# A change to a kernel

A Trainium2 kernel in raw Bass. Each change is traced through the code before it is run; then its result is given, and at the end why.

## The inputs

From the reference program:

~~~python
D_MODEL = 1024
BATCH = 1
SEQ = 512
DEPTH = 1
DEC_BATCH = 8
DEC_SEQ = 4
PAST_LEN = 256
PAGE_SIZE = 128
HEAD_DIM = 64
N_HEADS = 12
ATTN_WIDTH = N_HEADS * HEAD_DIM
CONV_CH = D_MODEL - ATTN_WIDTH
CONV_GROUPS = CONV_CH // HEAD_DIM
CONV_WIDTH = 31
IN_COLS = 3 * ATTN_WIDTH + 2 * CONV_CH
DILATIONS = ((128, 1), (512, 4), (2048, 16))
MAX_WINDOW = 2048
BAND_BLOCK = 128
ROPE_THETA = 10000.0
ATTN_SCALE = HEAD_DIM ** -0.5
NEG_INF = -1e30
N_KEYS = 128
N_EXPERTS = N_KEYS * N_KEYS
PEER_HEADS = 8
PEER_TOPK = 16
D_QUERY = 256
HALF_Q = D_QUERY // 2
PEER_CHUNK = 256
RMS_EPS = 1e-6
LN_EPS = 1e-5
kernel_name = 'hymba_conformer_dilated_peer_step'
_drawn_inputs = setup_inputs
def setup_inputs(seed: int = 0) -> dict:
    key = jax.random.key(seed)
    ks = jax.random.split(key, 20)
    w_buf = min(MAX_WINDOW, PAST_LEN)
    def nrm(k, shape, s):
        return s * jax.random.normal(k, shape, jnp.float32)
    return {
        'x_prompt': nrm(ks[0], (BATCH, SEQ, D_MODEL), 1.0),
        'x_sample': nrm(ks[1], (DEC_BATCH, DEC_SEQ, D_MODEL), 1.0),
        'cache_k': nrm(ks[2], (DEPTH, DEC_BATCH, w_buf, N_HEADS, HEAD_DIM), 1.0),
        'cache_v': nrm(ks[3], (DEPTH, DEC_BATCH, w_buf, N_HEADS, HEAD_DIM), 1.0),
        'state_conv': nrm(ks[4], (DEPTH, DEC_BATCH, CONV_WIDTH - 1, CONV_CH), 0.5),
        'norm1_g': 1.0 + nrm(ks[5], (DEPTH, D_MODEL), 0.01),
        'w_in': nrm(ks[6], (DEPTH, D_MODEL, IN_COLS), D_MODEL ** -0.5),
        'conv_w': nrm(ks[7], (DEPTH, CONV_WIDTH, CONV_CH), CONV_WIDTH ** -0.5),
        'conv_b': nrm(ks[8], (DEPTH, CONV_CH), 0.01),
        'conv_ln_g': 1.0 + nrm(ks[9], (DEPTH, CONV_CH), 0.01),
        'conv_ln_b': nrm(ks[10], (DEPTH, CONV_CH), 0.01),
        'w_out': nrm(ks[11], (DEPTH, D_MODEL, D_MODEL), D_MODEL ** -0.5),
        'norm2_g': 1.0 + nrm(ks[12], (DEPTH, D_MODEL), 0.01),
        'w_query': nrm(ks[13], (DEPTH, D_MODEL, PEER_HEADS * D_QUERY), D_MODEL ** -0.5),
        'sub_keys1': nrm(ks[14], (DEPTH, N_KEYS, HALF_Q), HALF_Q ** -0.5),
        'sub_keys2': nrm(ks[15], (DEPTH, N_KEYS, HALF_Q), HALF_Q ** -0.5),
        'expert_u': nrm(ks[16], (DEPTH, N_EXPERTS, D_MODEL), D_MODEL ** -0.5),
        'expert_v': nrm(ks[17], (DEPTH, N_EXPERTS, D_MODEL), 0.5),
        'final_g': 1.0 + nrm(ks[18], (D_MODEL,), 0.01),
    }
def setup_inputs(seed=0):
    import zlib
    import numpy as np
    out = dict(_drawn_inputs(seed))
    spreads = {}
    factors = {'norm1_g': 3.192,
     'conv_ln_g': 71.48,
     'conv_ln_b': 69.843,
     'final_g': 190.852,
     'conv_b': 4.051,
     'norm2_g': 22.762}
    for name, (base, spread) in spreads.items():
        noise = np.random.default_rng([zlib.crc32(name.encode()), seed]).standard_normal(out[name].shape)
        drawn = base * np.exp(spread * noise) if base else spread * noise
        out[name] = __import__('jax').numpy.asarray(drawn.astype(out[name].dtype))
    for name, factor in factors.items():
        out[name] = (out[name] * factor).astype(out[name].dtype)
    return out
~~~

## The kernel

This version passes the check below. Parts that the changes do not touch are left out, as marked.

~~~python
from contextlib import ExitStack
import numpy as np
import concourse.bass as bass
from concourse import mybir
F32 = mybir.dt.float32
F32R = mybir.dt.float32r
BF16 = mybir.dt.bfloat16
U32 = mybir.dt.uint32
ALU = mybir.AluOpType
ACT = mybir.ActivationFunctionType
AX_X = mybir.AxisListType.X
P = 128
D = 1024
KT = D // P
SEQ = 512
DEC_B, DEC_T = 8, 4
NS = DEC_B * DEC_T
T = SEQ + NS
HT = T // 2
TILES = 5
ROWS = [P] * 4 + [NS]
HD, NH = 64, 12
AW = NH * HD
PAIRS = NH // 2
CH = D - AW
TAPS = 31
PAST = 256
CB = 256
NCB = (3 * AW + 2 * CH) // CB
# ... lines 30 to 32 left out
SCALE = HD ** -0.5
RMS_EPS, LN_EPS = 1e-6, 1e-5
DILATIONS = ((128, 1), (512, 4), (2048, 16))
PH, TOPK, NK = 8, 16, 128
SLOTS = PH * TOPK
CPP = 16
PARTS = NK // CPP
CG = 4
# ... lines 41 to 74 stand in the diff
    starts = {n + sum(UNITS[gg][:k]): w + k for k in range(len(UNITS[gg]))}
    out, at, led, done = [], 0, 0, 0
    def lead(upto):
        nonlocal led
        while led < min(upto, count):
            if n + led in starts:
                out.append(("s", starts[n + led]))
# ... lines 82 to 96 stand in the diff
    out = []
    for gg in range(GROUPS):
# ... lines 99 to 101 left out
    half = HD // 2
# ... lines 103 to 133 left out
def spread(ap, shape):
    return ap.to_broadcast(shape)
def project(nc, d, s):
    with ExitStack() as ctx:
        sb = lambda n, sh, dt=F32: ctx.enter_context(nc.sbuf_tensor(n, sh, dt))
        sem = lambda n: ctx.enter_context(nc.semaphore(n))
# ... lines 140 to 154 left out
        proj_ps = [ctx.enter_context(nc.psum_tensor(f"proj{b}", [P, 512], F32)) for b in range(4)]
        turn_ps = [ctx.enter_context(nc.psum_tensor(f"turn{b}", [P, 512], F32)) for b in range(4)]
        ident_in = sem("ident_in")
        x0_in, x_in, tab_in, hist_in = sem("x0_in"), sem("x_in"), sem("tab_in"), sem("hist_in")
        w_loaded = [sem(f"w_in{n}") for n in range(NCB)]
        squared, meaned, rooted, rstd_ready = sem("squared"), sem("meaned"), sem("rooted"), sem("rstd_ready")
        xg_ready = sem("xg_ready")
        xtok_in = [sem(f"xtok_in{b}") for b in range(2)]
        block_done, evacuated = sem("block_done"), sem("evacuated")
        rot_ready, cos_ready, roped = sem("rot_ready"), sem("cos_ready"), sem("roped")
        g_ready = sem("g_ready")
        turned, turn_read = sem("turned"), sem("turn_read")
        kept_stored, k_stored, v_stored, g_stored = (sem(x + "_stored") for x in ("kept", "k", "v", "g"))
# ... lines 168 to 171 left out
        ident, qT, kT, v, gp, gs = s.ident, s.qT, s.kT, s.v, s.gp, s.gs
        @block.sync
        def _(sp):
            sp.dma_start(g1[:], d.g1).then_inc(tab_in, 16)
            sp.dma_start(xT[:, :, cols(0)], d.xT[:, :, cols(0)]).then_inc(x0_in, 16)
            for n in range(NCB):
                sp.dma_start(w[:, n], d.w_in[n]).then_inc(w_loaded[n], 16)
                if n == 1:
                    sp.dma_start(xT[:, :, P:T], d.xT[:, :, P:T]).then_inc(x_in, 16)
            sp.dma_start(gs[:, :, :, 0:TAPS - 1], d.state).then_inc(hist_in, 16)
            sp.dma_start(d.out_cs[:, 0:TAPS - 1 - DEC_T], d.state_rows[:, DEC_T:TAPS - 1]).then_inc(kept_stored, 16)
            for i in range(TILES):
# ... lines 184 to 186 left out
                sp.wait_ge(evacuated, NCB * i + 9)
# ... lines 188 to 200 left out
        def _(act):
# ... lines 202 to 303 left out
        def _(pe):
            def turn(i):
# ... lines 306 to 308 left out
                for b in range(4):
# ... lines 310 to 318 left out
                    ins.then_inc(turned, 1)
            for i in range(TILES):
                pe.wait_ge(xg_ready, 1 if i == 0 else 2)
                for n in range(NCB):
                    u = NCB * i + n
                    if i == 0:
                        pe.wait_ge(w_loaded[n], 16)
                    if u >= 4:
                        pe.wait_ge(evacuated, u - 3)
                    for k in range(KT):
                        ins = pe.matmul(proj_ps[u % 4][0:ROWS[i], 0:CB], xT[:, k, cols(i)], w[:, n, k],
# ... lines 330 to 334 left out
def mix(nc, d, s):
# ... lines 336 to 341 left out
    def rows(u):
        return P if u < UP else SROWS
    with ExitStack() as ctx:
        sb = lambda n, sh, dt=F32: ctx.enter_context(nc.sbuf_tensor(n, sh, dt))
        sem = lambda n: ctx.enter_context(nc.semaphore(n))
# ... lines 347 to 378 left out
        turned, copied, summed, normed = sem("turned"), sem("copied"), sem("summed"), sem("normed")
# ... lines 380 to 383 left out
        gained, biased, sig_ready, gated = sem("gained"), sem("biased"), sem("sig_ready"), sem("gated")
        g_turned, g_taken = sem("g_turned"), sem("g_taken")
        block = ctx.enter_context(nc.Block())
        ident, qT, kT, v, gp, gs, catT = s.ident, s.qT, s.kT, s.v, s.gp, s.gs, s.catT
# ... lines 388 to 444 left out
            def weigh(u):
                i, h = units[u]
                pe.wait_ge(copied, u + 1)
                if u >= 2:
                    pe.wait_ge(normed, u - 1)
                if u < UP:
                    for q in range(i + 1):
                        ins = pe.matmul(o_ps[u % 2][:, 0:HD], prT[:, u % 3, q * P:(q + 1) * P],
                                        v[:, q, h * HD:(h + 1) * HD], start=(q == 0), stop=(q == i))
                else:
                    for j in range(PAIRS):
                        for q in range(3):
                            m = P if q < 2 else NS
                            val = cv[:, h % RING, q, j * P:(j + 1) * P] if q < 2 else v[0:NS, 4, j * P:(j + 1) * P]
                            c = q * SROWS + 8 * j
                            ins = pe.matmul(o_ps[u % 2][:, 8 * j:8 * j + 8], val, prT[0:m, u % 3, c:c + 8],
                                            start=(q == 0), stop=(q == 2))
                ins.then_inc(summed, 1)
# ... lines 463 to 506 left out
            def copy(u):
                act.wait_ge(turned, u + 1)
                if u >= 3:
                    act.wait_ge(summed, u - 2)
                if u < UP:
                    n = keys(u)
                    nc.scalar.copy(prT[:, u % 3, 0:n], t_ps[u % 2][:, 0:n]).then_inc(copied, 1)
                else:
                    nc.scalar.copy(prT[:, u % 3, 0:2 * SROWS], t_ps[u % 2][:, 0:2 * SROWS])
                    nc.scalar.copy(prT[0:NS, u % 3, 2 * SROWS:3 * SROWS],
                                   t_ps[u % 2][0:NS, 2 * SROWS:3 * SROWS]).then_inc(copied, 1)
# ... lines 518 to 638 left out
def over(nc, stack, name, name_r, shape):
    at = -(-nc.sbuf_base // 32) * 32
    return (stack.enter_context(nc.sbuf_tensor(name, shape, F32)),
            nc.alloc_sbuf_tensor_at(name_r, shape, F32R, offset=at))
def wait(eng, sem, value):
    if not (isinstance(value, int) and value <= 0):
        eng.wait_ge(sem, value)
def choose(nc, d, s):
    with ExitStack() as ctx:
        sb = lambda n, sh, dt=F32: ctx.enter_context(nc.sbuf_tensor(n, sh, dt))
        sem = lambda n: ctx.enter_context(nc.semaphore(n))
        wo = sb("wo", [P, KT, D])
# ... lines 651 to 656 stand in the diff
        keysT = sb("keysT", [P, 2, NK])
        qh = sb("qh", [P, 4, T])
# ... lines 659 to 668 left out
        tops = sb("tops", [P, TILES, PH, TOPK])
        ef = sb("ef", [P, 2, TILES, PH, TOPK])
# ... lines 671 to 674 left out
        banks = [ctx.enter_context(nc.psum_tensor(f"bank{b}", [P, 512], F32)) for b in range(8)]
        wo_in, x_in, g2_in, keys_in, iota_in = sem("wo_in"), sem("x1_in"), sem("g2_in"), sem("keys_in"), sem("iota_in")
# ... lines 677 to 683 stand in the diff
        split_ready, hit_ready, picked, decoded = sem("split_ready"), sem("hit_ready"), sem("picked"), sem("decoded")
        shifted, gate_exp, gate_sum, gate_inv, gates = (sem(x) for x in ("shifted", "gate_exp", "gate_sum",
                                                                          "gate_inv", "gates"))
        first_half_done, tops_kept, sub_ready = sem("first_half_done"), sem("tops_kept"), sem("sub_ready")
# ... lines 688 to 693 stand in the diff
        def _(sp):
            sp.dma_start(wo[:], d.w_out).then_inc(wo_in, 16)
# ... lines 696 to 701 stand in the diff
                for b in range(4):
                    wait(sp, q_done, 4 * it + b - 3)
# ... lines 704 to 713 left out
        def _(pe):
# ... lines 715 to 779 left out
        def _(act):
            for i in range(TILES):
                r = ROWS[i]
# ... lines 783 to 788 stand in the diff
                nc.scalar.activation(rt[0:r, i:i + 1], ss[0:r, i:i + 1], ACT.Sqrt).then_inc(rooted, 1)
                act.wait_ge(inverted, i + 1)
                nc.scalar.activation(xr[0:r, i % 2], x1[0:r, i], ACT.Copy, scale=rt[0:r, i:i + 1]).then_inc(scaled, 1)
# ... lines 792 to 816 left out
        def _(pool):
# ... lines 818 to 828 left out
            def pick(it, hh):
                n = 2 * it + hh
                for half in range(2):
                    for part, (lo, hi, r) in enumerate(((0, 4, P), (4, 5, NS))):
                        pool.wait_ge(hit_ready, 4 * n + 2 * half + part + 1)
                        for i in range(lo, hi):
                            key = keyf[0:r, hh, half, i].rearrange("p (o k) -> p o k", o=1)
# ... lines 836 to 851 left out
            pick(PH // 2 - 1, 1)
# ... lines 853 to 859 stand in the diff
                for n in range(2):
                    dve.wait_ge(x_turned, 2 * i + n + 1)
                    g = g2[:, 4 * n:4 * n + 4].rearrange("p (k o) -> p k o", o=1)
# ... lines 863 to 868 stand in the diff
                    dve.wait_ge(outed, 2 * i + n + 1)
                    nc.vector.tensor_tensor(x1[0:r, i, n * 512:(n + 1) * 512], x1[0:r, i, n * 512:(n + 1) * 512],
                                            banks[2 * (i % 2) + n][0:r], ALU.add).then_inc(added, 1)
# ... lines 872 to 879 left out
            def search(it, hh, i):
# ... lines 881 to 887 left out
                key = [i16[0:r, hh, i, half] for half in range(2)]
# ... lines 889 to 983 left out
            for lo, hi, r in parts:
                nc.vector.tensor_reduce(gsum[0:r, lo:hi], tops[0:r, lo:hi], AX_X, ALU.add).then_inc(gate_sum, 1)
# ... lines 986 to 988 left out
            for n, (lo, hi, r) in enumerate(parts):
                dve.wait_ge(gate_inv, n + 1)
                for i in range(lo, hi):
# ... lines 992 to 997 stand in the diff
                nc.vector.tensor_copy(dst[:, SEQ:T], banks[3][:, n * NS:(n + 1) * NS]).then_inc(slot_taken, 1)
            dve.wait_ge(slot_taken, 3)
            nc.vector.tensor_copy(w3[:, 0], wf[:]).then_inc(w_step, 1)
            dve.wait_ge(w_step, 1)
            nc.vector.tensor_tensor(rest[:], wf[:], w3[:, 0], ALU.subtract).then_inc(w_step, 1)
            dve.wait_ge(w_step, 2)
            nc.vector.tensor_copy(w3[:, 1], rest[:]).then_inc(w_step, 1)
            dve.wait_ge(w_step, 3)
            nc.vector.tensor_tensor(w3[:, 2], rest[:], w3[:, 1], ALU.subtract).then_inc(w_step, 1)
def experts(nc, d, s):
# ... lines 1008 to 1029 stand in the diff
        iota_in, consts = sem("iota_in"), sem("consts")
        a_done, acted, gated = sem("a_done"), sem("acted"), sem("gated")
        v_done, y_added = sem("v_done"), sem("y_added")
# ... lines 1033 to 1035 left out
        h_rounded, h_split = sem("h_rounded"), sem("h_split")
# ... lines 1037 to 1059 stand in the diff
                part, gg = before(part, gg)
            if c == CG:
# ... lines 1062 to 1066 left out
        def _(sp):
# ... lines 1068 to 1083 stand in the diff
                        load_v(*before(part, gg), *at) if at[0] < VS else load_v(part, gg, 0)
            load_u(0, 0, 0)
            run_parts(sp, group)
            for m in range(1, VS):
# ... lines 1088 to 1119 stand in the diff
                m, w = BPP * part + n, unit_of[n]
# ... lines 1121 to 1123 left out
                wait(pe, built, m - 1)
# ... lines 1125 to 1129 left out
            for what, n in build_steps():
# ... lines 1131 to 1138 stand in the diff
                        weigh(*before(part, gg), *at)
                    if what == "b":
# ... lines 1141 to 1148 stand in the diff
                part, gg, c, q = chunk(part, gg, c)
                act.wait_ge(u_in[c % 2], 16 * (2 * (GROUPS * part + gg) + c // 2 + 1))
                nc.scalar.copy(u_high[:, c % 2], u[:, c % 2]).then_inc(u_rounded, 1)
# ... lines 1152 to 1170 stand in the diff
                        gelu(part, gg, *at)
                    if what == "p":
# ... lines 1173 to 1183 stand in the diff
        def _(pool):
            def low(part, whole, high, rounded, value):
                pool.wait_ge(rounded, value)
                return nc.gpsimd.tensor_tensor(part, whole, high.bitcast(F32), ALU.subtract)
            def split_u(part, gg, c):
                part, gg, c, q = chunk(part, gg, c)
                low(u_low[:, c % 2], u[:, c % 2], u_high[:, c % 2], u_rounded, q + 1).then_inc(u_split, 1)
# ... lines 1191 to 1203 stand in the diff
                        split_p(part, gg, *at)
# ... lines 1205 to 1234 stand in the diff
                dve.wait_ge(consts, 1)
                nc.vector.tensor_tensor(eq2[:, :, 0:n], count_c[:, :, 0:n], spread(key, [P, CPP, n]), ALU.is_equal
                                        ).then_inc(eq_ready, 1)
# ... lines 1238 to 1244 stand in the diff
                if w == UPP - 1:
                    nc.vector.tensor_scalar(e2T[:], e2T[:], -float(CPP), None, ALU.add).then_inc(moved, 1)
# ... lines 1247 to 1286 stand in the diff
        sem = lambda n: ctx.enter_context(nc.semaphore(n))
        x1 = sb("x1_back", [P, TILES, D])
# ... lines 1289 to 1293 left out
        x_in, g_in = sem("x_in"), sem("g_in")
# ... lines 1295 to 1301 stand in the diff
            sp.dma_start(x1[0:NS, 4], d.x1[SEQ:T]).then_inc(x_in, 16)
            sp.dma_start(gf[:], spread(d.gf, [P, D])).then_inc(g_in, 16)
            for i in range(TILES):
                sp.wait_ge(done, i + 1)
                sp.dma_start(d.out_y[i * P:i * P + ROWS[i]], xo[0:ROWS[i], i]).then_inc(stored, 16)
# ... lines 1307 to 1313 stand in the diff
                    for j in range(4):
                        ins = pe.transpose(banks[q % 4][0:ROWS[i], j * P:(j + 1) * P], yT[:, 4 * n + j, cols(i)],
                                           ident[:])
                    ins.then_inc(turned, 1)
        @block.scalar
        def _(act):
# ... lines 1320 to 1329 left out
        def _(dve):
            dve.wait_ge(x_in, 32)
            dve.wait_ge(g_in, 16)
            def gain(i):
                r = ROWS[i]
                dve.wait_ge(scaled, i + 1)
                nc.vector.tensor_tensor(xo[0:r, i], xo[0:r, i], gf[0:r], ALU.mult).then_inc(done, 1)
            for i in range(TILES):
# ... lines 1338 to 1344 stand in the diff
                nc.vector.tensor_scalar(ss[0:r, i:i + 1], ss[0:r, i:i + 1], 1.0 / D, RMS_EPS, ALU.mult, ALU.add
# ... lines 1346 to 1354 left out
def build(nc, d):
    with ExitStack() as ctx:
        def kept(stack, name, shape, dt=F32):
            return stack.enter_context(nc.sbuf_tensor(name, shape, dt))
# ... lines 1359 to 1369 left out
        s["h2T"], s["h_low"] = over(nc, ctx, "h2T", "h_low", [P, KT, T])
# ... lines 1371 to 1377 stand in the diff
           conv_ln_g, conv_ln_b, w_out, norm2_g, w_query, sub_keys1, sub_keys2,
# ... lines 1379 to 1385 left out
    given = {
# ... lines 1387 to 1405 left out
        "w_q": c(f(w_query)[0].reshape(KT, P, 2 * PH, P).transpose(2, 1, 0, 3)),
# ... lines 1407 to 1412 stand in the diff
    outs = {
# ... lines 1414 to 1425 left out
    d["x1"] = nc.dram_tensor("x1_kept", (T, D), F32, kind="Internal").ap()
# ... lines 1427 to 1434 left out
~~~

## The check

Each version is built for the chip and then run in the instruction-level simulator with its race detector on. The run must end, and the outputs must be finite and agree with the reference within bounds. A version can fail by a data race, a semaphore race, a deadlock, NaN or inf, wrong values, a read of memory that it has not written, or a refusal by the build. The simulator fills memory that was never written with NaN and refuses most reads of bytes that still belong to an earlier tile.

## Change 1, to the kernel above

~~~diff
--- before.py
+++ after.py
@@ -41,34 +41,48 @@
 GROUPS = CPP // CG
 NG = PARTS * GROUPS
 TB = 8
-BPP = T // TB
-UNITS = ((4, 4), (5, 5, 5, 5), (5, 5, 5, 5), (5, 5, 5, 5))
+DT = T - P
+BPP = DT // TB
+UNITS = ((4, 4), (4, 4, 4, 3), (4, 4, 4, 3), (4, 4, 3, 3))
 UPP = sum(len(g) for g in UNITS)
 UT_MAX = max(max(g) for g in UNITS) * TB
 HOTS = 4
+LEAD = 2
 VS = 4
 VC = D // VS
+PPH = PARTS // 2
+FPP = SLOTS // PPH
+FPG = FPP // GROUPS
+ROW_BUFS = 4
+assert FPP % ROW_BUFS == 0
 assert sum(map(sum, UNITS)) == BPP and UPP % 2 == 0 and BPP % HOTS == 0
-def group_steps(gg, build, weigh, last=False):
+def group_steps(gg, build, weigh, last=False, fetch=None):
     heavy = []
     for c in range(CG):
         if not (last and c == CG - 1):
             heavy.append(("u", c + 1))
-        heavy.append(("a", c, 0))
+        heavy.append(("a", c))
         if c or weigh:
-            heavy.append(("p", c - 1, 1))
-        heavy += [("a", c, 1), ("p", c, 0)]
+            heavy.append(("p", c - 1))
         if weigh:
             lo, hi = (c, c + 1) if gg else (2 * c, 2 * c + 2) if c < 2 else (VS, VS)
             for m in range(lo, hi):
                 heavy.append(("w", m + 1))
-                heavy += [("v", m * KT // VS + k, z) for k in range(KT // VS) for z in range(2)]
+                heavy += [("v", m * KT // VS + k) for k in range(KT // VS)]
     if not weigh:
         heavy.append(("w", VS))
+    if fetch is not None:
+        tasks = [i for i, x in enumerate(heavy) if x[0] in "av"]
+        for j in reversed(range(FPG)):
+            heavy.insert(tasks[(j + 1) * len(tasks) // FPG - 1] + 1, ("d", FPG * gg + j))
+        if gg == 0:
+            heavy.insert(0, ("i",))
+        if gg == GROUPS - 1 and fetch == 0:
+            heavy.append(("c",))
     if not build:
         return heavy
     cost = {"a": 2, "v": 1}
-    skip = 0 if gg else 1 + max([i for i, x in enumerate(heavy) if x[0] == "v"], default=2)
+    skip = 0 if gg else 1 + max([i for i, x in enumerate(heavy) if x[0] == "v"], default=1)
     total = sum(cost.get(x[0], 0) for x in heavy[skip:])
     n, w = sum(map(sum, UNITS[:gg])), sum(map(len, UNITS[:gg]))
     count = sum(UNITS[gg])
@@ -82,15 +96,17 @@
             out.append(("h", n + led))
             led += 1
     for i, step in enumerate(heavy):
-        out.append(step)
+        now = 0
         if i >= skip:
             at += cost.get(step[0], 0)
-            while done < count and done * total < count * at:
-                lead(done + 3)
-                out.append(("b", n + done))
-                done += 1
+            now = max(0, -(-count * at // total) - done)
+            if now:
+                lead(done + now + LEAD)
         elif step[0] in "av":
-            lead(2)
+            lead(LEAD)
+        out.append(step)
+        out += [("b", done + n + k) for k in range(now)]
+        done += now
     assert done == count and led == count
     return out
 def build_steps():
@@ -651,6 +667,7 @@
         x1 = sb("x1", [P, TILES, D])
         xr = sb("xr", [P, 2, D])
         g2 = sb("g2", [P, KT])
+        g2_row = sb("g2_row", [P, D])
         ss = sb("ss2", [P, TILES])
         rt = sb("rt2", [P, TILES])
         wq = sb("wq", [P, 4, KT, P])
@@ -677,7 +694,7 @@
         wq_in = [sem(f"wq_in{b}") for b in range(4)]
         outed, added, squared, meaned = sem("outed"), sem("added"), sem("squared"), sem("meaned")
         rooted, inverted, scaled = sem("rooted"), sem("inverted"), sem("scaled")
-        x_turned, h_taken = sem("x_turned"), sem("h_taken")
+        x_turned, h_taken, h0_ready = sem("x_turned"), sem("h_taken"), sem("h0_ready")
         x1_stored = sem("x1_stored")
         q_done, q_taken, s_done, s_taken = sem("q_done"), sem("q_taken"), sem("s_done"), sem("s_taken")
         half_step, cand_ready, top_step = sem("half_step"), sem("cand_ready"), sem("top_step")
@@ -688,6 +705,7 @@
         slot_turned, slot_taken, w_step = sem("slot_turned"), sem("slot_taken"), sem("w_step")
         block = ctx.enter_context(nc.Block())
         ident, catT, h2T, e1T, e2T, w3 = s.ident, s.catT, s.h2T, s.e1T, s.e2T, s.w3
+        h0, row_f, w0 = s.h0, s.row_f, s.w0
         HALVES = 10
         TOPS = 5
         @block.sync
@@ -696,6 +714,7 @@
             sp.dma_start(x1[:, 0:4], d.x[0:SEQ].rearrange("(i p) n -> p i n", p=P)).then_inc(x_in, 16)
             sp.dma_start(x1[0:NS, 4], d.x[SEQ:T]).then_inc(x_in, 16)
             sp.dma_start(g2[:], d.g2).then_inc(g2_in, 16)
+            sp.dma_start(g2_row[:], spread(d.g2_row, [P, D])).then_inc(g2_in, 16)
             sp.dma_start(keysT[:], d.keysT).then_inc(keys_in, 16)
             sp.dma_start(iota[:], d.iota[:, 0:TOPK]).then_inc(iota_in, 16)
             def load(it):
@@ -783,6 +802,8 @@
                 act.wait_ge(added, 2 * (i + 1))
                 if i >= 2:
                     act.wait_ge(x_turned, 2 * (i - 1))
+                if i == 2:
+                    act.wait_ge(h0_ready, 1)
                 nc.scalar.activation(xr[0:r, i % 2], x1[0:r, i], ACT.Square, accum_out=ss[0:r, i:i + 1]
                                      ).then_inc(squared, 1)
                 act.wait_ge(meaned, i + 1)
@@ -853,7 +874,7 @@
         @block.vector
         def _(dve):
             dve.wait_ge(x_in, 32)
-            dve.wait_ge(g2_in, 16)
+            dve.wait_ge(g2_in, 32)
             dve.wait_ge(iota_in, 16)
             def take(i):
                 r = ROWS[i]
@@ -863,6 +884,8 @@
                     nc.vector.tensor_tensor(h2T[:, 4 * n:4 * n + 4, cols(i)],
                                             banks[4 + 2 * (i % 2) + n][:, 0:4 * r].rearrange("p (k t) -> p k t", t=r),
                                             spread(g, [P, 4, r]), ALU.mult).then_inc(h_taken, 1)
+                if i == 0:
+                    nc.vector.tensor_tensor(h0[:], xr[:, 0], g2_row[:], ALU.mult).then_inc(h0_ready, 1)
             for i in range(TILES):
                 r = ROWS[i]
                 for n in range(2):
@@ -992,6 +1015,12 @@
                     inv = gsum[0:r, i].rearrange("p (h o) -> p h o", o=1)
                     ins = nc.vector.tensor_tensor(tops[0:r, i], tops[0:r, i], spread(inv, [r, PH, TOPK]), ALU.mult)
                 ins.then_inc(gates, 1)
+            dve.wait_ge(decoded, 4 * PH)
+            flat = lambda x: x.rearrange("p h k -> p (h k)")
+            nc.vector.scalar_tensor_tensor(out=row_f[:], in0=flat(ef[:, 0, 0]), scalar=float(NK),
+                                           in1=flat(ef[:, 1, 0]), op0=ALU.mult, op1=ALU.add)
+            dve.wait_ge(gates, 1)
+            nc.vector.tensor_copy(w0[:], flat(tops[:, 0]))
             dve.wait_ge(slot_turned, 1)
             for n, dst in enumerate((e1T, e2T, wf)):
                 nc.vector.tensor_copy(dst[:, 0:SEQ], banks[n][:])
@@ -1008,22 +1037,27 @@
     with ExitStack() as ctx:
         sb = lambda n, sh, dt=F32: ctx.enter_context(nc.sbuf_tensor(n, sh, dt))
         sem = lambda n: ctx.enter_context(nc.semaphore(n))
-        gate, p_high = over(nc, ctx, "gate", "p_high", [P, 2, CPP, T])
-        p_low = sb("p_low", [P, 2 * CG, T], F32R)
+        gate, p_high = over(nc, ctx, "gate", "p_high", [P, 2, CPP, DT])
+        p_low = sb("p_low", [P, 2 * CG, DT], F32R)
         u, u_low = over(nc, ctx, "u", "u_low", [P, 2, KT, P])
         u_high = sb("u_high", [P, 2, KT, P], F32R)
         vv, v_low = over(nc, ctx, "vv", "v_low", [P, 2, CG, VC])
         v_high = sb("v_high", [P, 2, CG, VC], F32R)
-        h_high = sb("h_high", [P, KT, T], F32R)
-        gel = sb("gel", [P, 4, HT])
+        h_high = sb("h_high", [P, KT, DT], F32R)
+        gel = sb("gel", [P, 4, DT])
+        rows = sb("rows", [P, ROW_BUFS, D])
+        row_u = sb("row_u", [P, FPP], U32)
+        dots = sb("dots", [P, FPP])
+        coef = sb("coef", [P, SLOTS])
+        coef_p = sb("coef_p", [P, FPP])
         hot = sb("hot", [P, HOTS, NK, TB], BF16)
         eq2 = sb("eq2", [P, CPP, UT_MAX], BF16)
         wsec = sb("wsec", [P, 2, 3, CPP, UT_MAX], BF16)
         iota_f = sb("iota_f", [P, NK])
         count_k = sb("count_k", [P, NK, TB], BF16)
         count_c = sb("count_c", [P, CPP, UT_MAX], BF16)
-        a_ps = [ctx.enter_context(nc.psum_tensor(f"a_ps{b}", [P, 512], F32)) for b in range(4)]
-        y_ps = [ctx.enter_context(nc.psum_tensor(f"y_ps{b}", [P, 512], F32)) for b in range(2)]
+        a_ps = [ctx.enter_context(nc.psum_tensor(f"a_ps{b}", [P, 512], F32)) for b in range(2)]
+        y_ps = [ctx.enter_context(nc.psum_tensor(f"y_ps{b}", [P, 512], F32)) for b in range(4)]
         g_ps = [ctx.enter_context(nc.psum_tensor(f"g_ps{b}", [P, 512], F32)) for b in range(2)]
         u_in = [sem(f"u_in{b}") for b in range(2)]
         v_in = [sem(f"v_in{b}") for b in range(2)]
@@ -1037,23 +1071,30 @@
         u_rounded, u_split = sem("u_rounded"), sem("u_split")
         v_rounded, v_split = sem("v_rounded"), sem("v_split")
         p_rounded, p_split = sem("p_rounded"), sem("p_split")
+        fetched = [sem(f"fetched{n}") for n in range(ROW_BUFS)]
+        numbered, row_used, y0_zero = sem("numbered"), sem("row_used"), sem("y0_zero")
+        dots_gelu, coef_ready = sem("dots_gelu"), sem("coef_ready")
         block = ctx.enter_context(nc.Block())
+        h0, row_f, w0, y0 = s.h0, s.row_f, s.w0, s.y0
         h2T, h_low, e1T, e2T, w3, yT = s.h2T, s.h_low, s.e1T, s.e2T, s.w3, s.yT
         unit_of = [w for w, m in enumerate(m for g in UNITS for m in g) for _ in range(m)]
         unit_at = [unit_of.index(w) for w in range(UPP)]
-        def slab(tensor, par, c, z):
-            return tensor[:, bass.ds(par, 1), c, z * HT:(z + 1) * HT].rearrange("p o t -> p (o t)")
+        def slab(tensor, par, c):
+            return tensor[:, bass.ds(par, 1), c].rearrange("p o t -> p (o t)")
         def run_parts(eng, group):
             for gg in range(GROUPS):
-                group(0, gg, True)
-            with eng.Fori(1, PARTS - 1) as part:
+                group(0, gg, True, 0)
+            with eng.Fori(1, PPH) as part:
                 for gg in range(GROUPS):
-                    group(part, gg, True)
+                    group(part, gg, True, 0)
+            with eng.Fori(PPH, PARTS - 1) as part:
+                for gg in range(GROUPS):
+                    group(part, gg, True, 1)
             for gg in range(GROUPS):
-                group(PARTS - 1, gg, False)
-        def steps(part, gg, build):
+                group(PARTS - 1, gg, False, 1)
+        def steps(part, gg, build, phase):
             return group_steps(gg, build, not (isinstance(part, int) and part == 0 and gg == 0),
-                               isinstance(part, int) and part == PARTS - 1 and gg == GROUPS - 1)
+                               isinstance(part, int) and part == PARTS - 1 and gg == GROUPS - 1, phase)
         def chunk(part, gg, c):
             q = CG * (GROUPS * part + gg) + c
             if c < 0:
@@ -1068,16 +1109,16 @@
             sp.dma_start(iota_f[:], d.iota).then_inc(iota_in, 16)
             def load_u(part, gg, c):
                 part, gg, c, q = chunk(part, gg, c)
-                wait(sp, a_done, 2 * (q - 1))
+                wait(sp, a_done, q - 1)
                 sp.dma_start(u[:, c % 2], d.uT[bass.ds(q, 1)].rearrange("o p k e -> (o p) k e")
                              ).then_inc(u_in[c % 2], 16)
             def load_v(part, gg, m):
                 g = GROUPS * part + gg
-                wait(sp, v_done, 2 * KT // VS * (VS * g + m - 1))
+                wait(sp, v_done, KT // VS * (VS * g + m - 1))
                 sp.dma_start(vv[:, m % 2], d.v[:, bass.ds(g, 1), :, m * VC:(m + 1) * VC
                                                ].rearrange("p o c n -> p (o c) n")).then_inc(v_in[m % 2], 16)
-            def group(part, gg, build):
-                for what, *at in steps(part, gg, False):
+            def group(part, gg, build, phase):
+                for what, *at in steps(part, gg, False, phase):
                     if what == "u":
                         load_u(part, gg, *at)
                     if what == "w":
@@ -1088,32 +1129,30 @@
                 load_v(PARTS - 1, GROUPS - 1, m)
         @block.tensor
         def _(pe):
-            def activate(part, gg, c, z):
-                g = GROUPS * part + gg
-                q = 2 * (CG * g + c) + z
-                if z == 0:
-                    pe.wait_ge(u_split, CG * g + c + 1)
-                wait(pe, acted, q - 3)
-                half = slice(z * HT, (z + 1) * HT)
+            def activate(part, gg, c):
+                q = CG * (GROUPS * part + gg) + c
+                pe.wait_ge(u_split, q + 1)
+                wait(pe, acted, q - 1)
                 for k in range(KT):
-                    for n, (x, y) in enumerate(((u_high, h_high), (u_high, h_low), (u_low, h_high))):
-                        ins = pe.matmul(a_ps[2 * (c % 2) + z][:, 0:HT], x[:, c % 2, k], y[:, k, half],
+                    high, low = h_high[:, k], h_low[:, k, P:T]
+                    for n, (x, y) in enumerate(((u_high, high), (u_high, low), (u_low, high))):
+                        ins = pe.matmul(a_ps[c % 2][:, 0:DT], x[:, c % 2, k], y,
                                         start=(k == 0 and n == 0), stop=(k == KT - 1 and n == 2))
                 ins.then_inc(a_done, 1)
-            def weigh(part, gg, m, z):
+            def weigh(part, gg, m):
                 g = GROUPS * part + gg
-                q = 2 * (KT * g + m) + z
+                q = KT * g + m
                 of, at = m * P // VC, m * P % VC
-                if at == 0 and z == 0:
+                if at == 0:
                     pe.wait_ge(v_split, VS * g + of + 1)
-                if m == 0 and z == 0:
-                    pe.wait_ge(p_split, 2 * CG * (g + 1))
-                wait(pe, y_added, q - 1)
+                if m == 0:
+                    pe.wait_ge(p_split, CG * (g + 1))
+                wait(pe, y_added, q - 3)
                 for c in range(CG):
-                    high = slab(p_high, part % 2, CG * gg + c, z)
-                    low = p_low[:, CG * (gg % 2) + c, z * HT:(z + 1) * HT]
+                    high = slab(p_high, part % 2, CG * gg + c)
+                    low = p_low[:, CG * (gg % 2) + c]
                     for n, (x, y) in enumerate(((v_high, high), (v_high, low), (v_low, high))):
-                        ins = pe.matmul(y_ps[z][:, 0:HT], x[:, of % 2, c, at:at + P], y,
+                        ins = pe.matmul(y_ps[m % 4][:, 0:DT], x[:, of % 2, c, at:at + P], y,
                                         start=(c == 0 and n == 0), stop=(c == CG - 1 and n == 2))
                 ins.then_inc(v_done, 1)
             def gates(part, n):
@@ -1131,8 +1170,8 @@
                 if what == "b":
                     gates(0, n)
             pe.wait_ge(h_split, KT)
-            def group(part, gg, build):
-                for what, *at in steps(part, gg, build):
+            def group(part, gg, build, phase):
+                for what, *at in steps(part, gg, build, phase):
                     if what == "a":
                         activate(part, gg, *at)
                     if what == "v":
@@ -1141,8 +1180,7 @@
                         gates(part + 1, *at)
             run_parts(pe, group)
             for m in range(KT):
-                for z in range(2):
-                    weigh(PARTS - 1, GROUPS - 1, m, z)
+                weigh(PARTS - 1, GROUPS - 1, m)
         @block.scalar
         def _(act):
             def round_u(part, gg, c):
@@ -1152,19 +1190,17 @@
             def round_v(part, gg, m):
                 act.wait_ge(v_in[m % 2], 16 * (VS // 2 * (GROUPS * part + gg) + m // 2 + 1))
                 nc.scalar.copy(v_high[:, m % 2], vv[:, m % 2]).then_inc(v_rounded, 1)
-            def gelu(part, gg, c, z):
-                q = 2 * (CG * (GROUPS * part + gg) + c) + z
+            def gelu(part, gg, c):
+                q = CG * (GROUPS * part + gg) + c
                 wait(act, p_split, q - 3)
                 act.wait_ge(a_done, q + 1)
-                nc.scalar.activation(gel[:, (2 * c + z) % 4], a_ps[2 * (c % 2) + z][:, 0:HT],
-                                     ACT.Gelu_apprx_tanh).then_inc(acted, 1)
-            def round_p(part, gg, c, z):
+                nc.scalar.activation(gel[:, c % 4], a_ps[c % 2][:, 0:DT], ACT.Gelu_apprx_tanh).then_inc(acted, 1)
+            def round_p(part, gg, c):
                 part, gg, c, q = chunk(part, gg, c)
-                act.wait_ge(gated, 2 * q + z + 1)
-                nc.scalar.copy(slab(p_high, part % 2, CG * gg + c, z), gel[:, (2 * c + z) % 4]
-                               ).then_inc(p_rounded, 1)
-            def group(part, gg, build):
-                for what, *at in steps(part, gg, False):
+                act.wait_ge(gated, q + 1)
+                nc.scalar.copy(slab(p_high, part % 2, CG * gg + c), gel[:, c % 4]).then_inc(p_rounded, 1)
+            def group(part, gg, build, phase):
+                for what, *at in steps(part, gg, False, phase):
                     if what == "u":
                         round_u(part, gg, *at)
                     if what == "a":
@@ -1173,11 +1209,14 @@
                         round_p(part, gg, *at)
                     if what == "w":
                         round_v(*before(part, gg), *at) if at[0] < VS else round_v(part, gg, 0)
+                    if what == "c":
+                        act.wait_ge(row_used, FPP * (part + 1))
+                        nc.scalar.activation(dots[:], dots[:], ACT.Gelu_apprx_tanh).then_inc(dots_gelu, 1)
             for k in range(KT):
-                nc.scalar.copy(h_high[:, k], h2T[:, k]).then_inc(h_rounded, 1)
+                nc.scalar.copy(h_high[:, k], h2T[:, k, P:T]).then_inc(h_rounded, 1)
             round_u(0, 0, 0)
             run_parts(act, group)
-            round_p(PARTS - 1, GROUPS - 1, CG - 1, 1)
+            round_p(PARTS - 1, GROUPS - 1, CG - 1)
             for m in range(1, VS):
                 round_v(PARTS - 1, GROUPS - 1, m)
         @block.gpsimd
@@ -1191,13 +1230,27 @@
             def split_v(part, gg, m):
                 low(v_low[:, m % 2], vv[:, m % 2], v_high[:, m % 2], v_rounded,
                     VS * (GROUPS * part + gg) + m + 1).then_inc(v_split, 1)
-            def split_p(part, gg, c, z):
+            def split_p(part, gg, c):
                 part, gg, c, q = chunk(part, gg, c)
-                wait(pool, v_done, 2 * KT * (GROUPS * part + gg - 1))
-                low(p_low[:, CG * (gg % 2) + c, z * HT:(z + 1) * HT], gel[:, (2 * c + z) % 4],
-                    slab(p_high, part % 2, CG * gg + c, z), p_rounded, 2 * q + z + 1).then_inc(p_split, 1)
-            def group(part, gg, build):
-                for what, *at in steps(part, gg, False):
+                wait(pool, v_done, KT * (GROUPS * part + gg - 1))
+                low(p_low[:, CG * (gg % 2) + c], gel[:, c % 4],
+                    slab(p_high, part % 2, CG * gg + c), p_rounded, q + 1).then_inc(p_split, 1)
+            def fetch(part, j, phase):
+                if j == 0:
+                    pool.wait_ge(numbered, part + 1)
+                wait(pool, row_used, FPP * part + j - ROW_BUFS + 1)
+                pool.wait_ge(consts, 1)
+                table = d.v.rearrange("a g c n -> (a g c) n") if phase else d.u_rows
+                nc.gpsimd.indirect_dma_start(rows[:, j % ROW_BUFS], None, table,
+                                             bass.IndirectOffsetOnAxis(ap=row_u[:, j:j + 1], axis=0)
+                                             ).then_inc(fetched[j % ROW_BUFS], 16)
+            def group(part, gg, build, phase):
+                for what, *at in steps(part, gg, False, phase):
+                    if what == "i":
+                        for j in range(ROW_BUFS - 1):
+                            fetch(part, j, phase)
+                    if what == "d" and at[0] + ROW_BUFS - 1 < FPP:
+                        fetch(part, at[0] + ROW_BUFS - 1, phase)
                     if what == "u":
                         split_u(part, gg, *at)
                     if what == "p":
@@ -1205,30 +1258,31 @@
                     if what == "w":
                         split_v(*before(part, gg), *at) if at[0] < VS else split_v(part, gg, 0)
             for k in range(KT):
-                low(h_low[:, k], h2T[:, k], h_high[:, k], h_rounded, k + 1).then_inc(h_split, 1)
+                low(h_low[:, k, P:T], h2T[:, k, P:T], h_high[:, k], h_rounded, k + 1).then_inc(h_split, 1)
             split_u(0, 0, 0)
             run_parts(pool, group)
-            split_p(PARTS - 1, GROUPS - 1, CG - 1, 1)
+            split_p(PARTS - 1, GROUPS - 1, CG - 1)
             for m in range(1, VS):
                 split_v(PARTS - 1, GROUPS - 1, m)
         @block.vector
         def _(dve):
             dve.wait_ge(iota_in, 16)
-            nc.vector.memset(yT[:], 0.0)
+            nc.vector.memset(yT[:, :, P:T], 0.0)
+            nc.vector.memset(y0[:], 0.0).then_inc(y0_zero, 1)
             iota = iota_f[:].rearrange("p (k o) -> p k o", o=1)
             nc.vector.tensor_copy(count_c[:], spread(iota[:, 0:CPP], [P, CPP, UT_MAX]))
             nc.vector.tensor_copy(count_k[:], spread(iota, [P, NK, TB])).then_inc(consts, 1)
             def one_hots(part, n):
                 wait(dve, g_done, BPP * part + n - (HOTS - 1))
                 dve.wait_ge(consts, 1)
-                key = e1T[:, n * TB:(n + 1) * TB].rearrange("p (o t) -> p o t", o=1)
+                key = e1T[:, P + n * TB:P + (n + 1) * TB].rearrange("p (o t) -> p o t", o=1)
                 nc.vector.tensor_tensor(hot[:, n % HOTS], count_k[:], spread(key, [P, NK, TB]), ALU.is_equal
                                         ).then_inc(hot_ready, 1)
             def second(part, w):
                 uw = UPP * part + w
                 t0 = unit_at[w] * TB
                 n = unit_of.count(w) * TB
-                key = e2T[:, t0:t0 + n].rearrange("p (o t) -> p o t", o=1)
+                key = e2T[:, P + t0:P + t0 + n].rearrange("p (o t) -> p o t", o=1)
                 if w == 0:
                     wait(dve, moved, part)
                 wait(dve, w_ready, uw)
@@ -1238,7 +1292,7 @@
                 wait(dve, g_done, BPP * part + (unit_at[w - 1] if w else unit_at[UPP - 1] - BPP))
                 dve.wait_ge(eq_ready, uw + 1)
                 for i in range(3):
-                    wi = w3[:, i, t0:t0 + n].rearrange("p (o t) -> p o t", o=1)
+                    wi = w3[:, i, P + t0:P + t0 + n].rearrange("p (o t) -> p o t", o=1)
                     ins = nc.vector.tensor_tensor(wsec[:, w % 2, i, :, 0:n], eq2[:, :, 0:n], spread(wi, [P, CPP, n]),
                                                   ALU.mult)
                 ins.then_inc(w_ready, 1)
@@ -1247,40 +1301,73 @@
             def take_gates(part, n):
                 dve.wait_ge(g_done, BPP * part + n + 1)
                 if n == 0:
-                    wait(dve, v_done, 2 * KT * GROUPS * (part - 1))
+                    wait(dve, v_done, KT * GROUPS * (part - 1))
                 dve.wait_ge(consts, 1)
                 src = g_ps[n % 2][:, 0:TB * 3 * CPP].rearrange("p (t w c) -> p t c w", t=TB, w=3)
                 dst = gate[:, bass.ds(part % 2, 1), :, n * TB:(n + 1) * TB].rearrange("p o c t -> p t (o c)")
                 nc.vector.tensor_reduce(dst, src, AX_X, ALU.add).then_inc(built, 1)
-            def multiply(part, gg, c, z):
-                q = 2 * (CG * (GROUPS * part + gg) + c) + z
-                if gg == 0 and c == 0 and z == 0:
+            def multiply(part, gg, c):
+                q = CG * (GROUPS * part + gg) + c
+                if gg == 0 and c == 0:
                     dve.wait_ge(built, BPP * (part + 1))
                 dve.wait_ge(acted, q + 1)
-                x = gel[:, (2 * c + z) % 4]
-                nc.vector.tensor_tensor(x, x, slab(gate, part % 2, CG * gg + c, z), ALU.mult).then_inc(gated, 1)
-            def add(part, gg, m, z):
-                q = 2 * (KT * (GROUPS * part + gg) + m) + z
-                wait(dve, y_added, q - 2 * KT + 1)
+                x = gel[:, c % 4]
+                nc.vector.tensor_tensor(x, x, slab(gate, part % 2, CG * gg + c), ALU.mult).then_inc(gated, 1)
+            def add(part, gg, m):
+                q = KT * (GROUPS * part + gg) + m
+                wait(dve, y_added, q - KT + 1)
                 dve.wait_ge(v_done, q + 1)
-                acc = yT[:, m, z * HT:(z + 1) * HT]
-                nc.vector.tensor_tensor(acc, acc, y_ps[z][:, 0:HT], ALU.add).then_inc(y_added, 1)
+                acc = yT[:, m, P:T]
+                nc.vector.tensor_tensor(acc, acc, y_ps[m % 4][:, 0:DT], ALU.add).then_inc(y_added, 1)
+            def number(part, phase):
+                own = bass.ds(FPP * (part - PPH * phase), FPP)
+                wait(dve, row_used, FPP * part)
+                dve.wait_ge(consts, 1)
+                ins = nc.vector.tensor_scalar(row_u[:], row_f[:, own], 1.0, None, ALU.mult)
+                if phase:
+                    dve.wait_ge(coef_ready, PPH)
+                    ins = nc.vector.tensor_scalar(coef_p[:], coef[:, own], 1.0, None, ALU.mult)
+                ins.then_inc(numbered, 1)
+            def use_row(part, j, phase):
+                row = rows[:, j % ROW_BUFS]
+                dve.wait_ge(fetched[j % ROW_BUFS], 16 * (FPP // ROW_BUFS * part + j // ROW_BUFS + 1))
+                if phase:
+                    dve.wait_ge(row_used, FPP * part + j - 1)
+                    if j == 0:
+                        dve.wait_ge(numbered, part + 1)
+                    dve.wait_ge(y0_zero, 1)
+                    nc.vector.scalar_tensor_tensor(out=y0[:, j % 2], in0=row, scalar=coef_p[:, j:j + 1],
+                                                   in1=y0[:, j % 2], op0=ALU.mult, op1=ALU.add
+                                                   ).then_inc(row_used, 1)
+                else:
+                    nc.vector.tensor_tensor_reduce(out=row, in0=row, in1=h0[:], scale=1.0, scalar=0.0,
+                                                   op0=ALU.mult, op1=ALU.add, accum_out=dots[:, j:j + 1]
+                                                   ).then_inc(row_used, 1)
+            def coefficients(part):
+                own = bass.ds(FPP * part, FPP)
+                dve.wait_ge(dots_gelu, part + 1)
+                nc.vector.tensor_tensor(coef[:, own], dots[:], w0[:, own], ALU.mult).then_inc(coef_ready, 1)
             def build(part, what, n):
                 {"s": second, "h": one_hots, "b": take_gates}[what](part, n)
             for what, n in build_steps():
                 build(0, what, n)
-            def group(part, gg, do_build):
-                for what, *at in steps(part, gg, do_build):
+            def group(part, gg, do_build, phase):
+                for what, *at in steps(part, gg, do_build, phase):
                     if what == "a":
                         multiply(part, gg, *at)
                     elif what == "v":
                         add(*before(part, gg), *at)
+                    elif what == "i":
+                        number(part, phase)
+                    elif what == "d":
+                        use_row(part, *at, phase)
+                    elif what == "c":
+                        coefficients(part)
                     elif what in "shb":
                         build(part + 1, what, *at)
             run_parts(dve, group)
             for m in range(KT):
-                for z in range(2):
-                    add(PARTS - 1, GROUPS - 1, m, z)
+                add(PARTS - 1, GROUPS - 1, m)
 def finish(nc, d, s):
     with ExitStack() as ctx:
         sb = lambda n, sh, dt=F32: ctx.enter_context(nc.sbuf_tensor(n, sh, dt))
@@ -1295,7 +1382,7 @@
         turned, added, squared, meaned = sem("turned"), sem("added"), sem("squared"), sem("meaned")
         rooted, inverted, scaled, done, stored = (sem(x) for x in ("rooted", "inverted", "scaled", "done", "stored"))
         block = ctx.enter_context(nc.Block())
-        ident, yT = s.ident, s.yT
+        ident, yT, y0 = s.ident, s.yT, s.y0
         @block.sync
         def _(sp):
             sp.dma_start(x1[:, 0:4], d.x1[0:SEQ].rearrange("(i p) n -> p i n", p=P)).then_inc(x_in, 16)
@@ -1307,7 +1394,7 @@
             sp.wait_ge(stored, 16 * TILES)
         @block.tensor
         def _(pe):
-            for i in range(TILES):
+            for i in range(1, TILES):
                 for n in range(2):
                     q = 2 * i + n
                     wait(pe, added, q - 3)
@@ -1338,7 +1425,11 @@
                 r = ROWS[i]
                 for n in range(2):
                     q = 2 * i + n
-                    dve.wait_ge(turned, q + 1)
+                    if i == 0:
+                        wait(dve, added, n)
+                        nc.vector.tensor_tensor(x1[:, 0], x1[:, 0], y0[:, n], ALU.add).then_inc(added, 1)
+                        continue
+                    dve.wait_ge(turned, q - 1)
                     half = x1[0:r, i, n * 512:(n + 1) * 512]
                     nc.vector.tensor_tensor(half, half, banks[q % 4][0:r], ALU.add).then_inc(added, 1)
                 dve.wait_ge(squared, i + 1)
@@ -1371,7 +1462,11 @@
         s["e1T"] = kept(ctx, "e1T", [P, T], BF16)
         s["e2T"] = kept(ctx, "e2T", [P, T], BF16)
         s["w3"] = kept(ctx, "w3", [P, 3, T], BF16)
+        s["h0"] = kept(ctx, "h0", [P, D])
+        s["row_f"] = kept(ctx, "row_f", [P, SLOTS])
+        s["w0"] = kept(ctx, "w0", [P, SLOTS])
         choose(nc, d, s)
+        s["y0"] = kept(ctx, "y0", [P, 2, D])
         experts(nc, d, s)
         finish(nc, d, s)
 def kernel(x_prompt, x_sample, cache_k, cache_v, state_conv, norm1_g, w_in, conv_w, conv_b,
@@ -1407,6 +1502,8 @@
         "keysT": c(np.stack([f(sub_keys1)[0].T, f(sub_keys2)[0].T], 1)),
         "uT": c(f(expert_u)[0].reshape(NK, NK, KT, P).transpose(1, 3, 2, 0)),
         "v": c(f(expert_v)[0].reshape(NK, NG, CG, D)),
+        "u_rows": c(f(expert_u)[0]),
+        "g2_row": c(f(norm2_g)[0].reshape(1, D)),
         "gf": c(f(final_g).reshape(1, D)),
         "iota": np.tile(np.arange(NK, dtype=np.float32), (P, 1)),
     }
~~~

### Trace

1. The diff in order:
   - Constants: `DT` = 544-128 = 416, `BPP` = 52, new `UNITS`, `LEAD`, `PPH` = 4, `FPP` = 128//4 = 32, `FPG` = 8, `ROW_BUFS` = 4.
   - `group_steps`: loses the `z` halves, gains "d", "i" and "c" steps, and places "b" differently.
   - `choose`: adds `g2_row`, `h0`, `row_f`, `w0`, `h0_ready`, and a larger `g2_in` wait.
   - `experts` buffers: token tensors shrink to 416 columns. `rows`, `row_u`, `dots`, `coef` and `coef_p` are new. `a_ps` takes 2 banks and `y_ps` 4.
   - `experts` control: `run_parts` gets phases. Semaphores `fetched[4]`, `numbered`, `row_used`, `y0_zero`, `dots_gelu` and `coef_ready` are new.
   - PE, ACT, Pool and DVE: counts halve. Pool gains `fetch`; DVE gains `number`, `use_row` and `coefficients`.
   - `finish`: tile 0 comes from `y0`, and PE starts at tile 1.
   - `build` and the inputs: `h0`, `row_f`, `w0`, `y0`, `u_rows`, `g2_row`.

2. Constants. `UNITS` sums to 8+15+15+14 = 52 = `BPP`. `UPP` = 14 is even and 52 % 4 = 0, so the printed asserts hold. `UT_MAX` = 32.

3. `choose`. `h0[:]` reads `xr[:, 0]` times `g2_row`. ACT overwrites slot 0 at i = 2, and `act.wait_ge(h0_ready, 1)` stands before that Square. `g2_in` now gets two DMAs and the wait is the full 32. `row_f` is ef0*128+ef1, which is key1*128+key2. That matches `uT`, transposed so key2 leads, and the `(a g c)` flattening of `v`. `w0` follows `gates` ≥ 1, the increment on the last of tiles 0..3. The writers of `decoded` are left out.

4. Space and banks. PSUM is 2+4+2 = 8 banks, and a 416-column fp32 output is 1664 bytes, inside 2048.
   - SBUF allocated in `experts`, in bytes: gate 53248, p_low 13312, four u/v buffers of 8192 (32768), h_high 13312, gel 6656, rows 16384, small row buffers 896, hot 8192, eq2 1024, wsec 6144, iota_f 512, count_k 2048, count_c 1024. That is 155520.
   - Named kept tensors: ident 512 if it is [P, P] fp32, h2T 17408, yT 17408 if it has its own space, e1T+e2T 2176, w3 3264, h0 4096, row_f and w0 1024, y0 8192. That is 54080.
   - The total is 209600, against about 208 KiB. Declarations in `build` are left out, so this fits on what is printed, with about 3,200 bytes to spare, but is not certain.

5. PE, ACT and the token path. `activate` waits `acted` ≥ q-1 with two `a_ps` banks, so the last reader of bank c%2, gelu q-2, has finished. `weigh` waits `y_added` ≥ q-3 with four banks, so add q-4 is done. `gelu` waits `p_split` ≥ q-3 for its four `gel` slots. These counts agree.

6. Where do the "d" steps land? The line is `heavy.insert(tasks[(j + 1) * len(tasks) // FPG - 1] + 1, ("d", FPG * gg + j))`, for j from 7 down to 0. With weighing there are 4 "a" and 8 "v" tasks, so 12: j = 0 gives 12//8-1 = 0, j = 1 gives 2, and j = 7 gives 11. No index is negative and the order rises. Those groups are sound.

7. The first group, part 0 and gg 0, has `weigh` False from `not (isinstance(part, int) and part == 0 and gg == 0)`, while phase is 0, so `fetch is not None` holds. Its list by index is: 0 u1, 1 a0, 2 u2, 3 a1, 4 p0, 5 u3, 6 a2, 7 p1, 8 u4, 9 a3, 10 p2, 11 w4. `tasks` = [1, 3, 6, 9], length 4. The index is (j+1)*4//8-1: j = 7 gives 3, j = 6 and 5 give 2, j = 4 and 3 give 1, j = 2 and 1 give 0, and j = 0 gives 0-1 = -1. Index -1 picks the last task.

8. The inserts by hand. d7 goes to 10, d6 and d5 to 7, d4 and d3 to 4, d2 and d1 to 2. The list then begins u1, a0, d1, d2, u2, a1, d3, d4, p0, u3, a2. d0 goes to position 9+1 = 10, in front of a2. With "i" put first, the row steps run d1, d2, d3, d4, d0, d5, d6, d7. Every engine reads this same list; the build steps inserted for DVE keep the order.

9. Does Pool survive that order? At "i" it fetches rows 0, 1, 2. At d1 it calls `fetch(0, 4)`, waiting `row_used` ≥ 4-4+1 = 1. At d2 it calls `fetch(0, 5)`, needing 2. At d3 it calls `fetch(0, 6)`, needing 3. At d4 comes `fetch(0, 7)`, needing 4. Only at d0 does it call `fetch(0, 3)`.

10. DVE in the same order: `use_row(0, 1)` waits `fetched[1]` ≥ 16, supplied at "i", so `row_used` becomes 1. `use_row(0, 2)` makes it 2. `use_row(0, 3)` waits `fetched[3]` ≥ 16*(0+0+1). The only fetches into slot 3 in this part's beginning are j = 3 and j = 7, both behind Pool's `fetch(0, 6)`.

11. So Pool stands at `row_used` ≥ 3 with the value at 2, and DVE stands at `fetched[3]` ≥ 16 with it at 0. `row_used` is incremented only by `use_row`, on DVE, which executes its stream in order. Can the intervening steps break the cycle? They cannot: a1 and u2 come before both waits, and no other engine increments either semaphore. The two waits hold each other on every schedule.

12. A second consequence of the bad order: `fetch(0, 4)` rewrites `rows[:, 0]` after `use_row(0, 1)`, while row 0 is unused. Nothing waits for fetch 0's `fetched[0]`. The Trainium skill's page on DMA says two DMAs through the same engine are not ordered, so a strict detector might take these two writes as unordered. But fetch 0 was issued before fetch 1 on the same queue, whose completion was awaited, and by the same page each SDMA engine's increment lands only after its earlier writes, so an actual overlap is excluded.

13. Remaining places. `number` waits `row_used` ≥ 32*part before rewriting `row_u` and `coef_p`. `coefficients` follows `dots_gelu`. Phase 1 adds into `y0[:, j % 2]` behind `row_used` ≥ 32*part+j-1, which covers the add two rows back. In `finish`, `turned` ≥ q-1 runs 1 to 8 for q = 2..9, and tile 0's second add waits `added` ≥ 1. No fault appears there.

14. Weighing. The negative index puts d0 after d4 in the very first group, and the circular wait between Pool and DVE then follows on all schedules. The early rewrite of slot 0 comes slightly earlier, and a strict detector might name it first, but it depends on how queued DMAs are treated. The forecast is a hang in part 0, group 0, with the data race as the alternative.

Verdict before the run: it deadlocks (chance of passing: 4 in 100).

### Result

The version deadlocked.

~~~text
DeadlockException: Deadlock detected!
simulate(): machine quiescent with 15 timeline(s) still parked — deadlock:
  Core 0: PL waits for DVE, DVE waits for PL.
  The program has branches, so an instruction said to be still to come may never run.
  Core 0: PL is stuck at I-13981 (EventSemaphore, just before kernel.py:1244): row_used (Sem244) is 2 and must be >= 3. DVE I-20530 (ISA, kernel.py
~~~

## Trying a fix

Step 7 of the trace found it: index -1 sends `d0` behind `d4`. The message's `row_used` at 2 against 3 is Pool in `fetch(0, 6)`, as in step 11; the text is cut before DVE's values. The repair must keep that index at 0 or above.

~~~diff
--- before.py
+++ after.py
@@ -75,5 +75,5 @@
         tasks = [i for i, x in enumerate(heavy) if x[0] in "av"]
         for j in reversed(range(FPG)):
-            heavy.insert(tasks[(j + 1) * len(tasks) // FPG - 1] + 1, ("d", FPG * gg + j))
+            heavy.insert(tasks[max(0, (j + 1) * len(tasks) // FPG - 1)] + 1, ("d", FPG * gg + j))
         if gg == 0:
             heavy.insert(0, ("i",))
~~~

In the first group `d0`, `d1` and `d2` now follow `a0` in rising order; groups with 12 tasks stay as they were. At step j Pool needs `row_used` of only j, and DVE's row was fetched at "i" or three steps earlier, so the circle is gone, as is the early rewrite of slot 0. No space or count changes. The risk is a later fault that the hang hid, in phase 1, the loops or `finish`. Chance of passing: 77 in 100.

The patched version stopped with an error in the simulator.

~~~text
RuntimeError: Attempt to wait on semaphore #135 done but uncleared and last updated by hist_zero
~~~

### A second try, on top of the first

The first fault is gone; another one, hidden by the hang, now shows. The message says that a wait on semaphore 135 would use what `hist_zero`, a name likely of an earlier section, left in it: a number was handed out again uncleared. The deadlock message put `row_used` at 244, so `y0_zero`, `dots_gelu` and `coef_ready` likely are 245 to 247. The 11 printed semaphores of `finish` then need 248 to 258, but 256 semaphores end at 255. The change added 10: `h0_ready`, four `fetched`, `numbered`, `row_used`, `y0_zero`, `dots_gelu`, `coef_ready`. Unless the numbers handed out again are cleared, the repair must hand back at least 3. Five can share a semaphore that the same engine raises: `h0_ready` with `h_taken`, `dots_gelu` with `h_rounded`, and `numbered`, `y0_zero` and `coef_ready` with `consts`.

~~~diff
--- before.py
+++ after.py
@@ -695,5 +695,5 @@
         outed, added, squared, meaned = sem("outed"), sem("added"), sem("squared"), sem("meaned")
         rooted, inverted, scaled = sem("rooted"), sem("inverted"), sem("scaled")
-        x_turned, h_taken, h0_ready = sem("x_turned"), sem("h_taken"), sem("h0_ready")
+        x_turned, h_taken = sem("x_turned"), sem("h_taken")
         x1_stored = sem("x1_stored")
         q_done, q_taken, s_done, s_taken = sem("q_done"), sem("q_taken"), sem("s_done"), sem("s_taken")
@@ -804,5 +804,5 @@
                     act.wait_ge(x_turned, 2 * (i - 1))
                 if i == 2:
-                    act.wait_ge(h0_ready, 1)
+                    act.wait_ge(h_taken, 2)
                 nc.scalar.activation(xr[0:r, i % 2], x1[0:r, i], ACT.Square, accum_out=ss[0:r, i:i + 1]
                                      ).then_inc(squared, 1)
@@ -882,9 +882,9 @@
                     dve.wait_ge(x_turned, 2 * i + n + 1)
                     g = g2[:, 4 * n:4 * n + 4].rearrange("p (k o) -> p k o", o=1)
+                    if i == 0 and n == 1:
+                        nc.vector.tensor_tensor(h0[:], xr[:, 0], g2_row[:], ALU.mult)
                     nc.vector.tensor_tensor(h2T[:, 4 * n:4 * n + 4, cols(i)],
                                             banks[4 + 2 * (i % 2) + n][:, 0:4 * r].rearrange("p (k t) -> p k t", t=r),
                                             spread(g, [P, 4, r]), ALU.mult).then_inc(h_taken, 1)
-                if i == 0:
-                    nc.vector.tensor_tensor(h0[:], xr[:, 0], g2_row[:], ALU.mult).then_inc(h0_ready, 1)
             for i in range(TILES):
                 r = ROWS[i]
@@ -1073,6 +1073,5 @@
         p_rounded, p_split = sem("p_rounded"), sem("p_split")
         fetched = [sem(f"fetched{n}") for n in range(ROW_BUFS)]
-        numbered, row_used, y0_zero = sem("numbered"), sem("row_used"), sem("y0_zero")
-        dots_gelu, coef_ready = sem("dots_gelu"), sem("coef_ready")
+        row_used = sem("row_used")
         block = ctx.enter_context(nc.Block())
         h0, row_f, w0, y0 = s.h0, s.row_f, s.w0, s.y0
@@ -1212,5 +1211,5 @@
                     if what == "c":
                         act.wait_ge(row_used, FPP * (part + 1))
-                        nc.scalar.activation(dots[:], dots[:], ACT.Gelu_apprx_tanh).then_inc(dots_gelu, 1)
+                        nc.scalar.activation(dots[:], dots[:], ACT.Gelu_apprx_tanh).then_inc(h_rounded, 1)
             for k in range(KT):
                 nc.scalar.copy(h_high[:, k], h2T[:, k, P:T]).then_inc(h_rounded, 1)
@@ -1238,5 +1237,5 @@
             def fetch(part, j, phase):
                 if j == 0:
-                    pool.wait_ge(numbered, part + 1)
+                    pool.wait_ge(consts, part + PPH + 2 if phase else 2 * part + 2)
                 wait(pool, row_used, FPP * part + j - ROW_BUFS + 1)
                 pool.wait_ge(consts, 1)
@@ -1269,5 +1268,5 @@
             dve.wait_ge(iota_in, 16)
             nc.vector.memset(yT[:, :, P:T], 0.0)
-            nc.vector.memset(y0[:], 0.0).then_inc(y0_zero, 1)
+            nc.vector.memset(y0[:], 0.0)
             iota = iota_f[:].rearrange("p (k o) -> p k o", o=1)
             nc.vector.tensor_copy(count_c[:], spread(iota[:, 0:CPP], [P, CPP, UT_MAX]))
@@ -1326,7 +1325,7 @@
                 ins = nc.vector.tensor_scalar(row_u[:], row_f[:, own], 1.0, None, ALU.mult)
                 if phase:
-                    dve.wait_ge(coef_ready, PPH)
+                    dve.wait_ge(consts, 2 * PPH + 1)
                     ins = nc.vector.tensor_scalar(coef_p[:], coef[:, own], 1.0, None, ALU.mult)
-                ins.then_inc(numbered, 1)
+                ins.then_inc(consts, 1)
             def use_row(part, j, phase):
                 row = rows[:, j % ROW_BUFS]
@@ -1335,6 +1334,5 @@
                     dve.wait_ge(row_used, FPP * part + j - 1)
                     if j == 0:
-                        dve.wait_ge(numbered, part + 1)
-                    dve.wait_ge(y0_zero, 1)
+                        dve.wait_ge(consts, part + PPH + 2)
                     nc.vector.scalar_tensor_tensor(out=y0[:, j % 2], in0=row, scalar=coef_p[:, j:j + 1],
                                                    in1=y0[:, j % 2], op0=ALU.mult, op1=ALU.add
@@ -1346,6 +1344,6 @@
             def coefficients(part):
                 own = bass.ds(FPP * part, FPP)
-                dve.wait_ge(dots_gelu, part + 1)
-                nc.vector.tensor_tensor(coef[:, own], dots[:], w0[:, own], ALU.mult).then_inc(coef_ready, 1)
+                dve.wait_ge(h_rounded, KT + part + 1)
+                nc.vector.tensor_tensor(coef[:, own], dots[:], w0[:, own], ALU.mult).then_inc(consts, 1)
             def build(part, what, n):
                 {"s": second, "h": one_hots, "b": take_gates}[what](part, n)
~~~

Five semaphores fewer put the last of `finish` at about 253. `consts` is 1 after the setup and 2 * part + 2 after `number` in phase 0; it is 9 after four coefficient steps and part + 6 in phase 1. Each shared semaphore is raised by one engine in order, so later increments follow the counted ones. The risks are left-out allocations that take more numbers, and a fault in phase 1 or `finish` that has not run yet. Chance of passing: 77 in 100.

The patched version passed the check.

The pass confirms that the new order of the row steps runs to the end; the patched version was not run on a chip. It cures both faults. The numbers 245 to 258 and the origin of `hist_zero` were inferred past left-out lines, and the run shows only that five fewer semaphores suffice. The five sharings ran together, so none is proven alone. No part of the change is given up.

## Why change 1 failed

The line at fault is `heavy.insert(tasks[(j + 1) * len(tasks) // FPG - 1] + 1, ("d", FPG * gg + j))`. The rule comes from the code and from Python: a negative list index counts from the end and raises no error, and two in-order streams that each wait for the other's later increment never go on. Before the change there were no row steps and no such index.

A chip would hang too (not run); the Trainium skill's page on hangs lists unsatisfiable semaphore waits as a usual cause.

The second fault is one of number. The skill's overview gives a NeuronCore 256 semaphores, and the message of the second run shows that a number handed out again keeps its earlier use until it is cleared. The change added ten semaphores to sections that already used many. Before it the smaller total protected the later sections: by the second try's count, `finish` would have ended at 248. Events that one engine raises in order can share one semaphore, provided that the value of every wait counts all the increments up to and including the event that it waits for; later ones do no harm.

The trace in hindsight. The forecast was right, and by the true cause. Steps 7 and 8 decided it by inserting the row steps by hand for the one group with four tasks; steps 9 to 11 reach the message's values.

Step 1 is wrong on one detail: it says that the token tensors shrink to 416 columns, but `gel` grows, from `HT` = 272 columns to 416.

The trace missed the second fault. Step 1 lists the new semaphores and step 4 counts bytes and banks, but no step counts semaphores, and step 13 found no fault in `finish`.

The SBUF fit in step 4 rested on left-out declarations; the program was built, which settles that doubt for the build. Step 3 left the writers of `decoded` unseen, and the first stop came too early to test step 13. The pass of the patched version was with the race detector on, and so bears out, on the paths run, the waits of step 13, of which the one for `dots_gelu` now stands on a shared semaphore.

Step 12's rewrite, `fetch(0, 4)` writing slot 0 while `fetched[0]` was unwaited, was not reported in any run. The patched version lacks it: d0 comes first, so `use_row(0, 0)` waits `fetched[0]` before `row_used` reaches 1.

To carry over. When steps are spread over a task list by an index ending in `- 1`, compute it for the shortest list, here the first group without weighing, since a negative index wraps silently. Then run the producer's and consumer's waits in the resulting order. When a change adds semaphores, count them over all sections against the limit.
